# A change to a kernel

A Trainium2 kernel in raw Bass. Each change is traced through the code before it is run; then its result is given, and at the end why.

## The inputs

From the reference program:

~~~python
D_MODEL = 1024
BATCH = 1
SEQ = 256
DEPTH = 1
NSA_HEADS = 8
NSA_KV_GROUPS = 2
NSA_HEAD_DIM = 64
NSA_WIDTH = NSA_HEADS * NSA_HEAD_DIM
NSA_KV_WIDTH = NSA_KV_GROUPS * NSA_HEAD_DIM
CMP_LEN = 32
CMP_STRIDE = 16
CMP_HIDDEN = 256
SEL_BLOCK = 64
SEL_TOPN = 16
WINDOW = 512
Q_BLOCK = 128
ROPE_THETA = 500000.0
ROPE_DIM = NSA_HEAD_DIM // 4
RET_HEADS = 4
RET_QK_DIM = 128
RET_V_DIM = 256
RET_QK_WIDTH = RET_HEADS * RET_QK_DIM
RET_V_WIDTH = RET_HEADS * RET_V_DIM
RET_CHUNK = 128
RET_ROPE_BASE = 10000.0
RMS_EPS = 1e-6
GN_EPS = 1e-6
PROJ_SIZES = (
    NSA_WIDTH,
    NSA_KV_WIDTH,
    NSA_KV_WIDTH,
    NSA_KV_WIDTH,
    NSA_KV_WIDTH,
    NSA_KV_WIDTH,
    NSA_KV_WIDTH,
    NSA_HEADS * 3,
    NSA_WIDTH,
    RET_QK_WIDTH,
    RET_QK_WIDTH,
    RET_V_WIDTH,
    RET_V_WIDTH,
    D_MODEL,
    D_MODEL,
)
PROJ_TOTAL = sum(PROJ_SIZES)
N_MEM = 256
SSD_EXPAND = 2
D_INNER = SSD_EXPAND * D_MODEL
SSD_HEAD_DIM = 64
SSD_HEADS = D_INNER // SSD_HEAD_DIM
def setup_inputs(seed=0):
    out = dict(first_inputs(seed))
    for name, value in second_inputs(seed + 1).items():
        if name != "x":
            out[name + "_2"] = value
    return out
def setup_inputs(seed=0):
    import zlib
    import numpy as np
    out = dict(_drawn_inputs(seed))
    spreads = {}
    factors = {'b_nsa_gate': 3.271,
     'cmp_pe_k': 8.0,
     'cmp_pe_v': 6.053,
     'norm_mix_2': 2.699,
     'conv_b_2': 3.283,
     'ssd_norm_2': 3.26,
     'q_a_norm_2': 8.0,
     'kv_a_norm_2': 6.017,
     'norm_xattn_2': 8.0,
     'norm_mem_2': 8.0,
     'b_router_group_2': 29.56,
     'b_router_expert_2': 34.92,
     'norm_final_2': 7.885,
     'd_skip_2': 3.025,
     'norm_moe_2': 8.0}
    for name, (base, spread) in spreads.items():
        noise = np.random.default_rng([zlib.crc32(name.encode()), seed]).standard_normal(out[name].shape)
        drawn = base * np.exp(spread * noise) if base else spread * noise
        out[name] = jnp.asarray(drawn.astype(out[name].dtype))
    for name, factor in factors.items():
        out[name] = (out[name] * factor).astype(out[name].dtype)
    return out
~~~

## The kernel

This version passes the check below. Parts that the changes do not touch are left out, as marked.

~~~python
import numpy as np
import concourse.bass as bass
from concourse import mybir
from contextlib import ExitStack
P, TT, S, DM = 128, 2, 256, 1024
UW = 2048
NRAW, NSPL = 3, 3
EPS = 1e-6
TWO_PI = 6.283185307179586
PI_PARTS = (6.28125, 1.93500518798828125e-3, 3.019916050561733e-7)
NEXP = 32
TS = 32
NSLOT = 512
NOVER = (NSLOT - 1) // TS + 1
# ... lines 15 to 27 stand in the diff
               ("dt_b", 32), ("a_log", 32), ("d_skip", 32), ("b_rt", 36), ("w2k", 256), ("w2v", 128)):
    SMALL[_n] = (sum(w for _, w in SMALL.values()), _w)
# ... lines 30 to 33 left out
    def add(name, src, rows, cols, nk=4):
# ... lines 35 to 89 left out
def pair_plan():
    pairs = []
    for n in range(NEXP // 2):
        pairs.append(("e", n))
        if n in (3, 4, 5, 7, 9, 11, 13, 14):
            pairs.append(("o", len(pairs) - n - 1))
    return pairs
# ... lines 97 to 187 left out
def program(nc, x_d, mem_d, pos_d, cst_d, sml_d, dec_d, npost_d, nfin_d, w_d, ew_d, out_d):
# ... lines 189 to 191 left out
    NU = len(units)
# ... lines 193 to 196 left out
    PAIRS = pair_plan()
    NT = len(PAIRS)
    PLACE = [n + NEXP // 2 * (kind == "o") for kind, n in PAIRS]
# ... lines 200 to 202 left out
    with ctx:
        base = 16512
        def at(name, off, shape, dt=f32):
            n = 4 if dt != bf16 else 2
            size = n * int(np.prod(shape[1:]))
            assert off + size <= 229344, (name, off + size)
            return nc.alloc_sbuf_tensor_at(name, shape, dt, offset=off)
        KB = 1024
# ... lines 211 to 221 left out
        stat = at("stat", o, [P, 256]); o += KB
        ropt = at("ropt", o, [P, 8, TT * 16]); o += KB
        posi = at("posi", o, [P, TT], i32); o += 32
        A = o
# ... lines 226 to 228 left out
        C = lambda n: sub(CONST, cst, n)
        D = lambda n: sub(SMALL, sml, n)
        ident, tri, stri, ones = C("ident"), C("tri"), C("stri"), C("ones")
        a = A
        xn = at("xn", a, [P, TT, DM])
# ... lines 234 to 313 left out
        memt = at("memt", A + 8 * KB, [P, TT, DM])
        kx = at("kx", A + 16 * KB, [P, 8, S])
        vx = at("vx", A + 24 * KB, [P, TT, DM])
# ... lines 317 to 326 stand in the diff
            return t
# ... lines 328 to 333 stand in the diff
        cnt = small("cnt", [NEXP, P])
        flt = small("flt", [NEXP, P])
        tally = small("tally", [P, 2, NEXP])
        match = at("match", a[0], [P, NOVER, NEXP])
        mval = at("mval", a[0] + 2 * KB, [P, NOVER, NEXP])
        nfin = small("nfin", [P, DM])
# ... lines 340 to 342 left out
        codes = small("codes", [P, NPAIR, 4])
        upto = small("upto", [P, 4, NPAIR + 1])
        which_pair = small("which_pair", [P, 4, NPAIR])
        which_slot = at("which_slot", a[0], [P, 4, P])
        sT = small("sT", [P, 2, S], f32r)
        islot = small("islot", [P, P])
# ... lines 349 to 364 stand in the diff
        RSTD, NMAX, SUMS, RSUM, GF, CMAX, CSUM, CGATE, GATE, MISC = 32, 64, 80, 96, 112, 128, 144, 160, 192, 240
        CW, CB_ = SMALL["conv_w"][0], SMALL["conv_b"][0]
        MAXN = {("S", u): u + 1 for u in range(16)} | {("mS", u): 17 + u for u in range(16)} | {("xS", h): 33 + h for h in range(4)}
        ps = [ctx.enter_context(nc.psum_tensor(f"ps{i}", [P, 512], f32)) for i in range(8)]
        sems = {}
        def sem(name):
            if name not in sems:
                sems[name] = ctx.enter_context(nc.semaphore(name))
            return sems[name]
        raw_loaded = [sem(f"raw_loaded{i}") for i in range(NRAW)]
        hi_ready, lo_ready, weights_used = sem("hi_ready"), sem("lo_ready"), sem("weights_used")
# ... lines 376 to 390 left out
        def halves(v, do, sync, buf, hi, lo, k0, ready):
# ... lines 392 to 395 left out
            for j in range(2):
                b3 = buf[:, j, :].rearrange("p (c s) -> p c s", s=S)
                d = slice(k0 + 2 * j, k0 + 2 * j + 2)
                v.scalar_tensor_tensor(lo[:, d, :], b3, 0.5, hi[:, d, :].bitcast(f32), ALU.mult, ALU.subtract).then_inc(sem(ready), 1)
        MLA_FILL = [n for name in ("xbc1", "xbc2", "xbc3", "xbc4", "xbc5", "gm0", "gm1") for n in UNIT[name]]
        block = ctx.enter_context(nc.Block())
        ring_loaded = [sem(f"ring_loaded{i}") for i in range(NRING)]
        @block.sync
        def _(sp):
            further = {}
            for t in range(TT):
                sp.dma_start(x[:, t, :], x_d[:, t, :]).then_inc(sem(f"x{t}_loaded"), 16)
            sp.dma_start(cst[:, :], cst_d).then_inc(sem("cst_loaded"), 16)
            sp.dma_start(raw[:, 0, :], w_d[0]).then_inc(raw_loaded[0], 16)
            sp.dma_start(sml[:, :], sml_d).then_inc(sem("sml_loaded"), 16)
            sp.dma_start(posi[:, :], pos_d).then_inc(sem("pos_loaded"), 16)
            for n in range(1, NRAW):
                sp.dma_start(raw[:, n, :], w_d[n]).then_inc(raw_loaded[n], 16)
            with sp.Fori(1, NU // NRAW) as i:
                for j in range(NRAW):
                    sp.wait_ge(lo_ready, i * NRAW + (j + 1 - NRAW))
                    sp.dma_start(raw[:, j, :], w_d[bass.ds(i * NRAW + j, 1), :, :].rearrange("u p n -> (u p) n")).then_inc(raw_loaded[j], 16)
            for n in range(NU // NRAW * NRAW, NU):
                sp.wait_ge(lo_ready, n + 1 - NRAW)
                sp.dma_start(raw[:, n % NRAW, :], w_d[n]).then_inc(raw_loaded[n % NRAW], 16)
            sp.wait_ge(weights_used, UNIT["wp1"][-1] + 1)
# ... lines 422 to 432 stand in the diff
                    sp.wait_ge(sem(("first_used", "gu_full", "y_full")[which_part]), held + 1)
                dst = ring[n % NRING]
                if kind == "e":
                    sp.dma_start(dst, ew_d[3 * k + part]).then_inc(ring_loaded[n % NRING], 16)
                    continue
                if part == 0:
                    sp.wait_ge(sem("over_ready"), 1)
                    which = sp.value_load(overi[0:1, 0, k:k + 1], min_val=0, max_val=NEXP - 1)
                    more = sp.value_load(overi[0:1, 1, k:k + 1], min_val=0, max_val=1)
# ... lines 442 to 447 stand in the diff
                pool.wait_ge(hi_ready, value)
                for q in range(4):
                    c = slice(q * UW // 4, (q + 1) * UW // 4)
                    ins = pool.tensor_tensor(wlo[:, j, c], raw[:, j, c], whi[:, j, c].bitcast(f32), ALU.subtract)
                ins.then_inc(lo_ready, 1)
            with pool.Fori(0, NU // NSPL) as i:
                for j in range(NSPL):
                    lo(i * NSPL + (j + 1), j)
# ... lines 456 to 462 stand in the diff
            def hi_upto(last):
                while made[0] <= min(last, NU - 1):
# ... lines 465 to 468 left out
                    act.activation(whi[:, n % NSPL, :], raw[:, n % NRAW, :], ACT.Copy).then_inc(hi_ready, 1)
                    made[0] += 1
            def norm_squares(name, src, dst, tiles=range(TT)):
                for t in tiles:
                    act.activation(dst[:, t, :], src[:, t, :], ACT.Square, accum_out=stat[:, STAT[name] + t:STAT[name] + t + 1]).then_inc(sem("squares_" + name), 1)
            def hi_parts(name, nct, k0, gain=None, c0=0):
                for c in range(c0, nct):
# ... lines 476 to 478 left out
                    act.activation(xhi[:, k0 + c, :], pj(job)[:, c % 2 * S:c % 2 * S + S], ACT.Copy,
                                   scale=1.0 if gain is None else gain[:, c:c + 1]).then_inc(sem("xhi_ready"), 1)
# ... lines 481 to 506 left out
            act.activation(stat[:, 192:240], stat[:, 192:240], ACT.Tanh, scale=0.5).then_inc(sem("gates_tanh"), 1)
# ... lines 508 to 512 left out
            act.activation(xchi[:, :, :, :], xcf[:, :, :, :], ACT.Copy).then_inc(sem("xchi_ready"), 1)
            hi_upto(UNIT["w1v"][1] + 2)
            hi_upto(UNIT["zn"][1] + 2)
            def silu_gate(name, dst, c0):
                for j in range(2):
                    tanh_half((name, j), dst[:, c0 + 2 * j:c0 + 2 * j + 2, :]).then_inc(sem("tanh_" + name), 1)
            silu_gate("zn", znT, 0)
            act.wait_ge(sem("gelu_in"), 1)
            act.activation(hg[:, 2, :], hg[:, 1, :], ACT.Tanh, scale=0.7978845608028654).then_inc(sem("gelu_tanh"), 1)
# ... lines 522 to 526 left out
            def exps(S_, u, p_buf, sums, width0):
                act.wait_ge(sem("max_ready"), MAXN[(S_, u)])
                for t in range(TT):
                    c = slice(0, width0) if t == 0 else slice(width0, width0 + S)
                    k = 2 * (u % 8)
                    ins = act.activation(p_buf[:, c], pj((S_, u))[:, c], ACT.Exp, bias=stat[:, NMAX + k + t:NMAX + k + t + 1],
                                         accum_out=stat[:, sums + k + t:sums + k + t + 1])
# ... lines 534 to 540 left out
                exps("S", u, pr[:, u % 2, :], SUMS, P)
# ... lines 542 to 562 left out
            for t in range(TT):
                if t:
                    act.wait_ge(sem("squares_post"), 2)
                for i in range(2):
                    wait_full(act, (f"wo{i}", t))
                    k = STAT["post"] + 2 * t + i
                    act.activation(pr[:, i, :], pj((f"wo{i}", t))[:, :], ACT.Square, accum_out=stat[:, k:k + 1]).then_inc(sem("squares_post"), 1)
                act.wait_ge(sem("x1_ready"), t + 1)
                act.activation(xn[:, t, :], x[:, t, :], ACT.Square, accum_out=stat[:, STAT["u"] + t:STAT["u"] + t + 1]).then_inc(sem("squares_u"), 1)
            hi_upto(UNIT["wo1"][1] + 2)
            hi_parts("u", 8, 0, D("g_mix"))
            def conv_first(i):
                for j in range(2):
# ... lines 576 to 581 left out
                    for c in range(2):
                        k = 4 * i + 2 * j + c
                        act.activation(cv[:, j, c, :], pj(job)[:, c * S:c * S + S], ACT.Identity,
                                       scale=sml[:, CW + 72 + k:CW + 73 + k], bias=sml[:, CB_ + k:CB_ + k + 1]).then_inc(sem("conv_first"), 1)
# ... lines 586 to 589 left out
            for name, dst, w, junk, stat_, c0 in (("pa", pa, 416, 0, "qa", 32), ("pb", pb, 288, 384, "ck", 0)):
# ... lines 591 to 595 left out
                for t in range(TT):
                    wait_done(act, (name, t))
                    act.activation(qm[:, t, junk:junk + width], dst[:, t, c0:c0 + width], ACT.Square,
                                   accum_out=stat[:, STAT[stat_] + t:STAT[stat_] + t + 1]).then_inc(sem("squares_qa"), 1)
# ... lines 600 to 642 left out
            act.activation(dts[:, 5, 0:32], D("a_log"), ACT.Exp).then_inc(sem("dt_exp"), 1)
# ... lines 644 to 653 left out
            def scan_unit(n, half):
# ... lines 655 to 658 left out
                for j in range(2):
                    if n[0] == "z":
                        wait_full(act, (n, j))
                        act.activation(zt[:, j, 512 * k:512 * k + 512], pj((n, j))[:, :], ACT.Tanh, scale=0.5).then_inc(sem("tanh_z"), 1)
# ... lines 663 to 669 left out
            for i in range(8):
# ... lines 671 to 685 left out
                act.activation(yt[:, 1, :], zt[:, t, 512 * g:512 * g + 512], ACT.Square, accum_out=stat[:, STAT["y"] + i:STAT["y"] + i + 1]).then_inc(sem("squares_y"), 1)
# ... lines 687 to 695 left out
            for t in range(TT):
                hi_upto(UNIT["wp1"][1] + 1 + t)
                wait_done(act, ("wp1", t))
                act.activation(xn[:, t, :], x[:, t, :], ACT.Square, accum_out=stat[:, STAT["h"] + t:STAT["h"] + t + 1]).then_inc(sem("squares_h"), 1)
# ... lines 700 to 714 left out
            def cross_hi(h):
                wait_full(act, ("xO", h))
                act.activation(xhi[:, 8 + 2 * h:10 + 2 * h, :], pj(("xO", h))[:, :].rearrange("p (c s) -> p c s", s=S), ACT.Copy).then_inc(sem("xhi_ready"), 1)
# ... lines 718 to 733 left out
            for t in range(TT):
                wait_done(act, ("xo1", t))
# ... lines 736 to 748 stand in the diff
                act.activation(yhl[:, 0, :], ps[3][:, :], ACT.Copy, scale=w)
                act.activation(yhl[:, 1, :], ps[3][:, :], ACT.Copy, scale=w).then_inc(sem("y_hi_ready"), 1)
            for j in range(NT):
                silu(j)
                if j == 4:
                    act.wait_ge(sem("over_ready"), 1)
                    act.dma_start(nfin[:, :], nfin_d).then_inc(sem("nfin_loaded"), 16)
                if j == 0:
                    copy(("pT", 0), posT[:, :])
# ... lines 758 to 772 stand in the diff
            v = nc.vector
            steps = [0]
            hi_seen = [0]
            def do(ins):
                steps[0] += 1
                ins.then_inc(sem("dve_step"), 1)
            def sync():
                dve.wait_ge(sem("dve_step"), steps[0])
            def col(k, n=1):
                return stat[:, k:k + n]
            def inverse_roots(*items):
                w, m, t = ([col(MISC + k + i) for i in range(len(items))] for k in (6, 8, 10))
                for i, (dst, src, factor) in enumerate(items):
                    do(v.tensor_scalar(w[i], src, factor, EPS, ALU.mult, ALU.add))
                    do(v.tensor_scalar(m[i], src, -0.5 * factor, -0.5 * EPS, ALU.mult, ALU.add))
                sync()
                for i, (dst, _, _) in enumerate(items):
                    do(v.tensor_scalar(dst.bitcast(i32), w[i].bitcast(i32), -0.5, 1597463007.0, ALU.mult, ALU.add))
# ... lines 791 to 800 stand in the diff
                inverse_roots(*((col(k + RSTD + i), col(k + i), 1.0 / width) for i in range(n)))
            def norm_tile(name, src, dst, ready, t):
                dve.wait_ge(sem("squares_" + name), t + 1)
                rstd(name, 1, DM, t)
                k = STAT[name] + RSTD + t
                v.tensor_scalar(dst[:, t, :], src[:, t, :], col(k), None, ALU.mult).then_inc(sem(ready), 1)
# ... lines 807 to 840 left out
            v.tensor_copy(negb[:, :], C("negmask")).then_inc(sem("masks_ready"), 1)
            dve.wait_ge(sem("masks_ready"), 2)
            v.tensor_tensor(C("negmask"), tri, ident, ALU.subtract).then_inc(sem("masks_ready"), 1)
# ... lines 844 to 850 left out
                do(v.tensor_scalar(ang[:, 16 * t:16 * t + 16], C("invf"), col(MISC + t), None, ALU.mult))
# ... lines 852 to 870 left out
            v.tensor_scalar(D("conv_w"), D("conv_w"), 0.5, None, ALU.mult).then_inc(sem("conv_halved"), 1)
            v.tensor_scalar(D("conv_b"), D("conv_b"), 0.5, None, ALU.mult).then_inc(sem("conv_halved"), 1)
# ... lines 873 to 883 left out
            for t in range(TT):
                wait_done(dve, ("kv2", t))
                v.tensor_tensor(col(GATE + 24 * t, 24), nq[:, t, 1280:1304], D("b_gate"), ALU.add).then_inc(sem("gates_in"), 1)
# ... lines 887 to 896 left out
            for kv in range(2):
                pe_ = D("pe_k") if kv == 0 else D("pe_v")
                for j in range(2):
                    for g in range(2):
                        for late in range(2):
                            src = pj(("cT", 0))[64 * g:64 * g + 64, kv * S:kv * S + S].rearrange("p (c r) -> p r c", r=16)[:, j::2, late:late + 15]
                            dst = xcf[64 * j:64 * j + 64, kv, 8 * late:8 * late + 8, 15 * g:15 * g + 15]
# ... lines 904 to 907 left out
            v.tensor_tensor(xclo[:, :, :, :], xcf[:, :, :, :], xchi[:, :, :, :].bitcast(f32), ALU.subtract).then_inc(sem("xclo_ready"), 1)
# ... lines 909 to 944 left out
            v.tensor_tensor(cs[:, :, :], cs[:, :, :], col(CMAX, 16).unsqueeze(2).to_broadcast([P, 16, 15]), ALU.subtract).then_inc(sem("cmp_scores"), 1)
# ... lines 946 to 1005 left out
            def gated_parts(job, gate, k0, full, ready):
# ... lines 1007 to 1012 left out
                v.tensor_tensor(xlo[:, k0:k0 + 2, :], buf, xhi[:, k0:k0 + 2, :].bitcast(f32), ALU.subtract).then_inc(sem(ready), 1)
# ... lines 1014 to 1016 left out
                v.tensor_tensor(pT[:, h % 2, 0:S], pj(("A", h))[:, 0:S], decay[:, h, :], ALU.mult)
                release(v.tensor_tensor(pT[:, h % 2, S:S + P], pj(("A", h))[:, S:S + P], decay[:, h, 0:P], ALU.mult), ("A", h))
# ... lines 1019 to 1198 left out
            def seg_operand(q):
# ... lines 1200 to 1204 left out
                v.tensor_tensor(segR[:, q % 2, :].rearrange("p (h l) -> p h l", l=P), tri.unsqueeze(1).to_broadcast([P, 4, P]),
                                adt[:, t, h0:h0 + 4].unsqueeze(2).to_broadcast([P, 4, P]), ALU.mult).then_inc(sem("segR_ready"), 1)
# ... lines 1207 to 1226 left out
            def y_norm(g):
                dve.wait_ge(sem("squares_y"), 2 * g + 2)
                rstd("y", 2, 512, 2 * g)
                for t in range(TT):
                    d = zt[:, t, 512 * g:512 * g + 512]
                    v.tensor_scalar(d, d, col(STAT["y"] + RSTD + 2 * g + t), None, ALU.mult).then_inc(sem("y_ready"), 1)
            def state_operand(g):
# ... lines 1234 to 1236 left out
                v.tensor_tensor(xd[:, :].rearrange("p (h d) -> p h d", d=64), xtok[:, 0, 512 * g:512 * g + 512].rearrange("p (h d) -> p h d", d=64),
                                weight[:, 8 * g:8 * g + 8].unsqueeze(2).to_broadcast([P, 8, 64]), ALU.mult).then_inc(sem("xd_ready"), 1)
# ... lines 1239 to 1333 left out
            cross_weights(3)
            cross_lo(2)
# ... lines 1336 to 1341 stand in the diff
            release(v.tensor_tensor(R3(0, 36), pj(("rtt", 0))[:, 0:P].rearrange("p (t w) -> p t w", t=TT)[:, :, 0:36],
                                    D("b_rt").unsqueeze(1).to_broadcast([P, TT, 36]), ALU.add), ("rtt", 0))
# ... lines 1344 to 1361 left out
            v.tensor_tensor(rtl[:, 2, 0:8].rearrange("p (t w) -> p t w", t=TT), R3(0, 4), col(G0, 2).unsqueeze(2).to_broadcast([P, TT, 4]), ALU.subtract).then_inc(sem("router_arg"), 1)
# ... lines 1363 to 1375 left out
            v.tensor_tensor(rtl[:, 2, 8:10], col(E2, 2), col(E1, 2), ALU.subtract).then_inc(sem("router_arg"), 1)
            ALL4 = lambda t, w: t.unsqueeze(2).to_broadcast([P, 4, w])
            chosen = stat[:, NMAX + 4:NMAX + 12].rearrange("p (c x) -> p c x", c=2)[:, :, 2:4]
# ... lines 1379 to 1392 stand in the diff
            wait_done(dve, ("ds", 0))
            do(v.tensor_reduce(rank, prod[:, :, :, :].rearrange("p c t e -> p (c t) e"), AX.X, ALU.add))
            sync()
# ... lines 1396 to 1404 stand in the diff
            do(v.tensor_scalar(flt[:, :], cnt[:, :], float(TS), None, ALU.is_gt))
            for q in range(2, NSTEP + 1):
                sync()
                ins = v.scalar_tensor_tensor(flt[:, :], cnt[:, :], float(TS * q), flt[:, :], ALU.is_gt, ALU.add)
# ... lines 1409 to 1415 stand in the diff
            do(v.tensor_tensor(prod[:, :, :, :].rearrange("p c t e -> p (c t) e"), oh[:, :, :, :].rearrange("p c t e -> p (c t) e"),
                               tally[:, 0, :].unsqueeze(1).to_broadcast([P, 4, NEXP]), ALU.mult))
# ... lines 1418 to 1422 left out
            do(v.tensor_tensor(before_, before_, first_slot, ALU.subtract))
            sync()
            do(v.tensor_tensor(before_, before_, spill, ALU.mult))
            sync()
# ... lines 1427 to 1445 stand in the diff
            def owners(j):
                do(v.tensor_scalar(own[:, :], posT[:, :], -2.0 * TS * PLACE[j], C("slot"), ALU.add, ALU.is_equal))
                sync()
                v.tensor_tensor(sT[:, j % 2, :], own[:, 0:S], own[:, S:2 * S], ALU.add).then_inc(sem("owners_ready"), 1)
# ... lines 1450 to 1459 stand in the diff
                do(v.tensor_reduce(col(WG, 2), rtl[:, 2, 0:8].rearrange("p (t w) -> p t w", t=TT), AX.X, ALU.add))
                do(v.tensor_scalar(col(W1, 2), rtl[:, 2, 8:10], 1.0, None, ALU.add))
                do(v.scalar_tensor_tensor(upto[:, :, :], pair_first.unsqueeze(1).to_broadcast([P, 4, NPAIR + 1]), 2.0 * TS,
                                          ALL4(final, NPAIR + 1), ALU.mult, ALU.is_le))
# ... lines 1464 to 1475 left out
                dve.wait_ge(sem("islot_ready"), 1)
                v.tensor_tensor(which_slot[:, :, :], islot[:, :].unsqueeze(1).to_broadcast([P, 4, P]), ALL4(local, P), ALU.is_equal).then_inc(sem("which_ready"), 1)
# ... lines 1478 to 1490 left out
                do(v.tensor_tensor(mval[:, :, :], match[:, :, :], wide(C("iota")[:, 0:NEXP]), ALU.mult))
# ... lines 1492 to 1495 left out
            for j in range(NT):
# ... lines 1497 to 1504 stand in the diff
                    wait_full(dve, ("ws", 0))
                    release(v.tensor_copy(wslot[:, :], pj(("ws", 0))[:, 0:NPAIR]), ("ws", 0))
                    wait_done(dve, ("ws", 0))
# ... lines 1508 to 1526 stand in the diff
            def begin(job):
# ... lines 1528 to 1537 left out
            def parts(n, nk, nc_):
                pe.wait_ge(lo_ready, n + 1)
# ... lines 1540 to 1542 left out
            def tile_wait(after, first, k):
# ... lines 1544 to 1562 left out
            def gemm_unit_fm(name, part, hi, lo, k0=0, kt=8, after=None):
# ... lines 1564 to 1567 left out
                for c in range(nc_ // P):
# ... lines 1569 to 1571 left out
                    for k in range(nk):
                        cc = slice(c * P, c * P + P)
                        o_ = pj(job)[:, c % 2 * S:c % 2 * S + S]
                        tile_wait(after, c == 0, r0 + k)
                        first, last = r0 + k == 0 and c % 2 == 0, r0 + k == kt - 1
# ... lines 1577 to 1741 left out
            for h in range(4):
# ... lines 1743 to 1754 left out
                b, at_ = pj(("R", h)), pT[:, h % 2, :]
# ... lines 1756 to 1791 left out
            for c in range(8):
# ... lines 1793 to 1795 left out
                for k in range(2):
                    o_ = pj(job)[:, c % 2 * S:c % 2 * S + S]
# ... lines 1798 to 1979 left out
            for k in range(8):
                o_ = pj(("rt", 0))[0:36, 0:S]
# ... lines 1982 to 1989 left out
                ins = nc.tensor.transpose(pj(("rtt", 0))[:, 64 * t:64 * t + 36], lgt[:, t * P:t * P + P], ident[0:36, 0:36])
            end(ins, ("rtt", 0))
# ... lines 1992 to 2002 stand in the diff
            mm(b[:, 0:64], before, msum[:, :, :].rearrange("p t e -> p (t e)"), start=True, stop=False, skip_group_check=True)
            end(mm(b[:, 32:64], ones, msum[:, 0, :], start=False, stop=True, skip_group_check=True), ("ds", 0))
            begin(("cn", 0))
            for t in range(TT):
                ins = mm(pj(("cn", 0))[0:32, 0:P], msum[:, t, :], ones, start=t == 0, stop=t == 1)
# ... lines 2008 to 2014 stand in the diff
                ins = mm(pj(("od", 0))[:, 32 * k:32 * k + 32], flt[:, :], m[0:32, 0:32], start=k == 0, stop=k == 1, skip_group_check=True)
            end(ins, ("od", 0))
# ... lines 2017 to 2028 left out
            def unit(j, part, u):
                n = ENTRY[(j, part, u)]
                pe.wait_ge(ring_loaded[n % NRING], 16 * (n // NRING + 1))
                return ring[n % NRING].rearrange("p (k c) -> p k c", k=2 if part == 2 else 4)
            def act_transposed(j):
                pe.wait_ge(sem("gated"), j + 1)
                for f in range(2):
# ... lines 2036 to 2050 stand in the diff
            def down(j):
                wt = [unit(j, 2, u) for u in range(2)]
                pe.wait_ge(sem("aT_ready"), j + 1)
# ... lines 2054 to 2060 stand in the diff
                for b in range(4, 8):
                    pe.wait_ge(bank_done[b], TOTAL[b])
# ... lines 2063 to 2065 left out
            def combine(j):
                pe.wait_ge(sem("owners_ready"), j + 1)
                pe.wait_ge(sem("y_lo_ready"), j + 1)
                for t in range(TT):
                    for h in range(2):
                        ins = mm(ps[4 + 2 * t + h][:, :], sT[:, j % 2, t * P:t * P + P], yhl[:, h, :], start=False, stop=j == NT - 1)
                ins.then_inc(sem("combined"), 1)
            for j in range(NT):
# ... lines 2074 to 2081 stand in the diff
                if j == 1:
                    residual_in()
# ... lines 2084 to 2087 left out
def constants():
# ... lines 2089 to 2091 left out
    def put(name, a):
        o, w = CONST[name]
        c[:, o:o + w] = np.asarray(a, f).reshape(P, w)
# ... lines 2095 to 2106 left out
    ang = tok.astype(f)[:, :, None] * ret_inv
    put("rcos", np.cos(ang.astype(np.float64)))
# ... lines 2109 to 2115 stand in the diff
    return c, dec.astype(f)
def laid_out(inputs):
# ... lines 2118 to 2135 left out
    def put(name, v):
        o, width = SMALL[name]
        s[:, o:o + width] = np.broadcast_to(v, (P, width))
# ... lines 2139 to 2174 left out
~~~

## The check

Each version is built for the chip and then run in the instruction-level simulator with its race detector on. The run must end, and the outputs must be finite and agree with the reference within bounds. A version can fail by a data race, a semaphore race, a deadlock, NaN or inf, wrong values, a read of memory that it has not written, or a refusal by the build. The simulator fills memory that was never written with NaN and refuses most reads of bytes that still belong to an earlier tile.

## Change 1, to the kernel above

~~~diff
--- before.py
+++ after.py
@@ -15,13 +15,13 @@
 NPAIR = (NEXP + NOVER) // 2
 NSTEP = S // TS - 1
 FAR = 1048576.0
-NRING = 18
+NRING = 16
 SCAN_UNITS = ("z0", "z1", "z2", "z3", "gs0", "gs1")
 SCAN_FILL = ((("z1", 0), ("z1", 1)), (("z2", 0),), (("z2", 1), ("z3", 0)), (("z3", 1),), (("gs0", 0),), (("gs0", 1),), (("gs1", 0),), (("gs1", 1),))
 CONST = {}
 SMALL = {}
 for _n, _w in (("ident", 128), ("tri", 128), ("stri", 128), ("ones", 128), ("cmpmask", 30), ("cos", 16), ("sin", 16),
-               ("invf", 16), ("iota", 64), ("rcos", 128), ("rsin", 128), ("negmask", 128), ("slot", 1)):
+               ("invf", 16), ("iota", 64), ("rcos", 128), ("rsin", 128), ("negmask", 128), ("slot", 1), ("first", 24)):
     CONST[_n] = (sum(w for _, w in CONST.values()), _w)
 for _n, _w in (("g_pre", 8), ("g_mix", 8), ("g_xa", 8), ("g_mem", 8), ("g_moe", 8), ("g_ssd", 16), ("g_qa", 3),
                ("g_ckv", 2), ("conv_w", 96), ("conv_b", 24), ("pe_k", 16), ("pe_v", 16), ("b_gate", 24),
@@ -317,10 +317,13 @@
         qx = at("qx", A + 32 * KB, [P, 8, S])
         px = at("px", A + 40 * KB, [P, 2, 512])
         pxT = at("pxT", A + 44 * KB, [P, 2, 512])
-        a = [A + 8 * KB]
+        xnh = at("xnh", A + 8 * KB, [P, TT, DM], f32r)
+        xnl = at("xnl", A + 16 * KB, [P, TT, DM], f32r)
+        outp = at("outp", A + 8 * KB, [P, TT, DM])
+        a = [A + 24 * KB]
         def small(name, shape, dt=f32):
             size = (4 * int(np.prod(shape[1:])) + 31) // 32 * 32
-            if a[0] <= A + 40 * KB < a[0] + size:
+            if a[0] <= A + 56 * KB < a[0] + size:
                 a[0] = A + 80 * KB
             t = at(name, a[0], shape, dt)
             a[0] += size
@@ -328,6 +331,7 @@
         rtl = small("rtl", [P, 8, TT * 36])
         lgt = at("lgt", a[0], [36, S])
         sg = small("sg", [P, 256])
+        yhl = small("yhl", [P, 2, 512], f32r)
         oh = small("oh", [P, 2, TT, NEXP])
         msum = small("msum", [P, TT, NEXP])
         prod = small("prod", [P, 2, TT, NEXP])
@@ -349,16 +353,15 @@
         diag = at("diag", a[0], [P, 4, P])
         own = small("own", [P, 2 * S])
         wslot = small("wslot", [P, NPAIR])
-        hit = small("hit", [P, 4, 2 * TS])
-        pick = small("pick", [P, 2, TT, 2 * TS])
+        hit = small("hit", [P, 4, 2, 2 * TS])
+        pick = small("pick", [P, 2, TT, 4 * TS], f32r)
         posT = small("posT", [P, 2 * S])
-        xw = small("xw", [P, 2, 8, 2 * TS])
+        xw = at("xw", A, [P, 2, 8, 4 * TS])
         ac = small("ac", [2 * TS, 256])
         aT = small("aT", [P, 4 * TS])
-        yhl = small("yhl", [P, 2, 512], f32r)
-        slots = [A + (48 + 8 * i) * KB for i in range(4)]
+        slots = [A + (56 + 8 * i) * KB for i in range(3)]
         slots += [base + 8 * KB * i for i in (1, 2, 0)]
-        slots += [base + 8 * KB * i for i in (4, 7, 5, 8)] + [base + 80 * KB, base + 96 * KB, A + 40 * KB]
+        slots += [base + 8 * KB * i for i in (4, 7, 5, 8)] + [base + 80 * KB, base + 96 * KB]
         slots += [base + 8 * KB * i for i in (3, 6)] + [base + 72 * KB, base + 88 * KB]
         ring = [at(f"ring{i}", o, [P, UW])[:, :] for i, o in enumerate(slots)]
         STAT = {"x": 0, "post": 2, "u": 6, "qa": 8, "ck": 10, "y": 12, "mem": 20, "h": 22, "m": 24, "f": 26}
@@ -422,11 +425,11 @@
             for n, (j, part, u) in enumerate(RING):
                 kind, k = PAIRS[j]
                 k = 2 * k + u
-                if 4 <= n < 7:
-                    sp.wait_ge(lo_ready, NU - 6 + n)
-                if n == 7:
+                if 3 <= n < 6:
+                    sp.wait_ge(lo_ready, NU - 5 + n)
+                if n == 6:
                     sp.wait_ge(weights_used, NU - 1)
-                if n == 14:
+                if n == 12:
                     sp.wait_ge(weights_used, NU)
                 if n >= NRING:
                     held, which_part, _ = RING[n - NRING]
@@ -442,6 +445,10 @@
                     further[k] = (which, more)
                 which, more = further[k]
                 sp.dma_start(dst, ew_d[bass.ds(which * 3 + part, 1), :, :].rearrange("u p n -> (u p) n"), cond=more > 0).then_inc(ring_loaded[n % NRING], 16)
+            for i in range(2):
+                d = slice(512 * i, 512 * i + 512)
+                sp.wait_ge(sem("out_ready"), i + 1)
+                sp.dma_start(out_d[:, 0, d], outp[:, 0, d]).then_inc(sem("out_stored"), 16)
         @block.gpsimd
         def _(pool):
             def lo(value, j):
@@ -456,7 +463,7 @@
             for n in range(NU // NSPL * NSPL, NU):
                 lo(n + 1, n % NSPL)
             pool.wait_ge(sem("mn_ready"), 2)
-            nc.gpsimd.iota(islot[:, :], [[TS, 2], [0, 2], [1, TS]], base=0, channel_multiplier=0, allow_small_or_imprecise_dtypes=True).then_inc(sem("islot_ready"), 1)
+            nc.gpsimd.iota(islot[:, :], [[0, 2], [1, 2 * TS]], base=0, channel_multiplier=0, allow_small_or_imprecise_dtypes=True).then_inc(sem("islot_ready"), 1)
         @block.scalar
         def _(act):
             made = [0]
@@ -736,13 +743,15 @@
                 act.activation(xn[:, t, :], x[:, t, :], ACT.Square, accum_out=stat[:, STAT["m"] + t:STAT["m"] + t + 1]).then_inc(sem("squares_m"), 1)
             hi_upto(UNIT["xo1"][1] + 2)
             hi_parts("m", 8, 0, D("g_moe"))
+            for t in range(TT):
+                act.activation(xnh[:, t, :], xn[:, t, :], ACT.Copy).then_inc(sem("xnh_ready"), 1)
             act.wait_ge(sem("router_arg"), 1)
             act.activation(rtl[:, 2, 0:8], rtl[:, 2, 0:8], ACT.Exp).then_inc(sem("router_exp"), 1)
             act.wait_ge(sem("router_arg"), 2)
             act.activation(rtl[:, 2, 8:10], rtl[:, 2, 8:10], ACT.Exp).then_inc(sem("router_exp"), 1)
             def silu(j):
                 act.wait_ge(sem("gu_full"), j + 1)
-                act.activation(sg[:, :], ps[0][:, 0:256], ACT.Silu).then_inc(sem("silu_ready"), 1)
+                act.activation(sg[0:2 * TS, :], ps[0][0:2 * TS, 0:256], ACT.Silu).then_inc(sem("silu_ready"), 1)
             def y_hi(j):
                 act.wait_ge(sem("y_full"), j + 1)
                 w = wslot[:, PLACE[j]:PLACE[j] + 1]
@@ -758,15 +767,16 @@
                     wait_done(act, ("ws", 0))
                 y_hi(j)
             act.wait_ge(sem("combined"), NT)
-            for t in range(TT):
-                for h in range(2):
-                    k = STAT["f"] + 2 * t + h
-                    act.activation(xn[:, t, 512 * h:512 * h + 512], ps[4 + 2 * t + h][:, :], ACT.Square, accum_out=stat[:, k:k + 1]).then_inc(sem("squares_f"), 1)
-            for t in range(TT):
-                for i in range(2):
-                    d = slice(512 * i, 512 * i + 512)
-                    act.wait_ge(sem("out_ready"), 2 * t + i + 1)
-                    act.dma_start(out_d[:, t, d], xn[:, t, d]).then_inc(sem("out_stored"), 16)
+            junk = (outp[:, 0, 0:512], outp[:, 0, 512:1024], posT[:, :], own[:, :])
+            for k in range(4):
+                act.activation(junk[k], ps[4 + k][:, :], ACT.Square, accum_out=stat[:, STAT["f"] + k:STAT["f"] + k + 1]).then_inc(sem("squares_f"), 1)
+            act.wait_ge(sem("final_roots"), 1)
+            for i in range(2):
+                d = slice(512 * i, 512 * i + 512)
+                act.wait_ge(sem("gained"), i + 1)
+                act.activation(outp[:, 1, d], outp[:, 1, d], ACT.Copy, scale=stat[:, STAT["f"] + RSTD + 1:STAT["f"] + RSTD + 2]).then_inc(sem("last_ready"), 1)
+                act.wait_ge(sem("last_ready"), i + 1)
+                act.dma_start(out_d[:, 1, d], outp[:, 1, d]).then_inc(sem("out_stored"), 16)
             act.wait_ge(sem("out_stored"), 64)
         @block.vector
         def _(dve):
@@ -791,10 +801,10 @@
                 sync()
                 for _ in range(3):
                     for i, (dst, _, _) in enumerate(items):
-                        do(v.scalar_tensor_tensor(t[i], dst, m[i], dst, ALU.mult, ALU.mult))
+                        do(v.tensor_scalar(t[i], dst, dst, m[i], ALU.mult, ALU.mult))
                     sync()
                     for i, (dst, _, _) in enumerate(items):
-                        do(v.scalar_tensor_tensor(dst, t[i], 1.5, dst, ALU.add, ALU.mult))
+                        do(v.tensor_scalar(dst, t[i], 1.5, dst, ALU.add, ALU.mult))
                     sync()
             def rstd(name, n, width, extra=0):
                 k = STAT[name] + extra
@@ -1336,6 +1346,9 @@
             cross_lo(3)
             residual("xo", "m", "mn_ready")
             lo_parts("m", 8, 0, D("g_moe"))
+            for t in range(TT):
+                dve.wait_ge(sem("xnh_ready"), t + 1)
+                v.tensor_tensor(xnl[:, t, :], xn[:, t, :], xnh[:, t, :].bitcast(f32), ALU.subtract).then_inc(sem("xnl_ready"), 1)
             R3 = lambda k, w, o=0: rtl[:, k, :].rearrange("p (t w) -> p t w", t=TT)[:, :, o:o + w]
             copy(("rt", 0), lgt[:, :], rows=slice(0, 36), cols=slice(0, S))
             wait_full(dve, ("rtt", 0))
@@ -1379,14 +1392,16 @@
             first_slot, rank, spill, main, final, before_, local = (choice[:, k, :] for k in range(7))
             by_choice = lambda m: m.rearrange("p (c t) -> p c t", c=2)
             do(v.tensor_scalar(by_choice(first_slot), chosen, float(TS), None, ALU.mult))
-            def pick_rows(j, at_):
-                do(v.tensor_tensor(hit[:, :, :], C("iota").unsqueeze(1).to_broadcast([P, 4, 2 * TS]), ALL4(at_, 2 * TS), ALU.is_equal))
-                sync()
-                v.tensor_tensor(pick[:, j % 2, :, :], hit[:, 0:2, :], hit[:, 2:4, :], ALU.add).then_inc(sem("pick_ready"), 1)
-            def rows_out(j):
-                dve.wait_ge(sem("gathered"), j + 1)
-                v.tensor_tensor(xw[:, j % 2, :, :], ps[1][:, :].rearrange("p (k s) -> p k s", k=8),
-                                D("g_moe").unsqueeze(2).to_broadcast([P, 8, 2 * TS]), ALU.mult).then_inc(sem("rows_ready"), 1)
+            def pick_rows(g, at_, n=2):
+                do(v.tensor_tensor(hit[:, :, 0:n, :], C("iota").unsqueeze(1).unsqueeze(1).to_broadcast([P, 4, n, 2 * TS]),
+                                   at_.rearrange("p n c -> p c n").unsqueeze(3).to_broadcast([P, 4, n, 2 * TS]), ALU.is_equal))
+                sync()
+                v.tensor_tensor(pick[:, g % 2, :, :].rearrange("p t (n s) -> p t n s", n=2), hit[:, 0:2, :, :], hit[:, 2:4, :, :], ALU.add).then_inc(sem("pick_ready"), 1)
+            def rows_out(g, half):
+                dve.wait_ge(sem("gathered"), 2 * g + half + 1)
+                k = slice(4 * half, 4 * half + 4)
+                v.tensor_tensor(xw[:, g % 2, k, :], ps[1 + half][:, :].rearrange("p (k s) -> p k s", k=4),
+                                D("g_moe")[:, k].unsqueeze(2).to_broadcast([P, 4, 4 * TS]), ALU.mult).then_inc(sem("rows_ready"), 1)
             wait_full(dve, ("ds", 0))
             release(v.tensor_tensor(prod[:, :, :, :].rearrange("p c t e -> p c (t e)"), oh[:, :, :, :].rearrange("p c t e -> p c (t e)"),
                                     pj(("ds", 0))[:, 0:64].unsqueeze(1).to_broadcast([P, 2, 64]), ALU.mult), ("ds", 0))
@@ -1396,9 +1411,11 @@
             do(v.tensor_tensor(main, rank, first_slot, ALU.add))
             do(v.tensor_scalar(spill, rank, float(TS), None, ALU.is_ge))
             sync()
-            do(v.scalar_tensor_tensor(local, spill, FAR, main, ALU.mult, ALU.add))
-            sync()
-            pick_rows(0, local)
+            do(v.scalar_tensor_tensor(codes[:, 0, :], spill, FAR, main, ALU.mult, ALU.add))
+            sync()
+            do(v.tensor_scalar(codes[:, 1, :], codes[:, 0, :], -2.0 * TS, None, ALU.add))
+            sync()
+            pick_rows(0, codes[:, 0:2, :])
             wait_full(dve, ("cn", 0))
             release(v.tensor_copy(cnt[:, :], pj(("cn", 0))[0:32, 0:P]), ("cn", 0))
             wait_done(dve, ("cn", 0))
@@ -1409,7 +1426,8 @@
                 if q < NSTEP:
                     do(ins)
             ins.then_inc(sem("more_ready"), 1)
-            rows_out(0)
+            rows_out(0, 0)
+            rows_out(0, 1)
             wait_full(dve, ("od", 0))
             release(v.tensor_copy(tally[:, :, :], pj(("od", 0))[:, 0:64].rearrange("p (a e) -> p a e", a=2)), ("od", 0))
             wait_done(dve, ("od", 0))
@@ -1427,19 +1445,16 @@
             do(v.tensor_tensor(final, before_, main, ALU.add))
             sync()
             pair_first = C("iota")[:, 0:NPAIR + 1]
-            do(v.scalar_tensor_tensor(codes[:, :, :], pair_first[:, 0:NPAIR].unsqueeze(2).to_broadcast([P, NPAIR, 4]), -2.0 * TS,
-                                      final.unsqueeze(1).to_broadcast([P, NPAIR, 4]), ALU.mult, ALU.add))
+            do(v.tensor_tensor(codes[:, :, :], final.unsqueeze(1).to_broadcast([P, NPAIR, 4]),
+                               C("first").unsqueeze(2).to_broadcast([P, NPAIR, 4]), ALU.subtract))
             for i in range(4):
                 ins = v.tensor_scalar(diag[:, i, :], ident, choice[:, 4, i:i + 1], None, ALU.mult)
             ins.then_inc(sem("diag_ready"), 1)
             sync()
-            pick_rows(1, codes[:, PLACE[1], :])
+            pick_rows(1, codes[:, 2:4, :])
             def gate(j):
                 dve.wait_ge(sem("silu_ready"), j + 1)
-                for u in range(2):
-                    g = slice(64 * u, 64 * u + TS)
-                    ins = v.tensor_tensor(ac[TS * u:TS * u + TS, :], sg[g, :], ps[0][64 * u + TS:64 * u + 2 * TS, 0:256], ALU.mult)
-                ins.then_inc(sem("gated"), 1)
+                v.tensor_tensor(ac[:, :], sg[0:2 * TS, :], ps[0][2 * TS:4 * TS, 0:256], ALU.mult).then_inc(sem("gated"), 1)
             def act_copy(j):
                 dve.wait_ge(sem("aT_full"), j + 1)
                 v.tensor_copy(aT[:, :], ps[0][:, 256:256 + 4 * TS]).then_inc(sem("aT_ready"), 1)
@@ -1450,10 +1465,9 @@
             def y_lo(j):
                 dve.wait_ge(sem("y_hi_ready"), j + 1)
                 for b in range(2):
-                    for u in range(2):
-                        mine, other = slice(64 * u + TS * b, 64 * u + TS * b + TS), slice(64 * u + TS * (1 - b), 64 * u + TS * (1 - b) + TS)
-                        ins = v.scalar_tensor_tensor(yhl[other, b, :], ps[3][mine, :], wslot[mine, PLACE[j]:PLACE[j] + 1],
-                                                     yhl[mine, b, :].bitcast(f32), ALU.mult, ALU.subtract)
+                    mine, other = slice(2 * TS * b, 2 * TS * b + 2 * TS), slice(2 * TS * (1 - b), 2 * TS * (1 - b) + 2 * TS)
+                    ins = v.scalar_tensor_tensor(yhl[other, b, :], ps[3][mine, :], wslot[mine, PLACE[j]:PLACE[j] + 1],
+                                                 yhl[mine, b, :].bitcast(f32), ALU.mult, ALU.subtract)
                 ins.then_inc(sem("y_lo_ready"), 1)
             def slot_weights():
                 dve.wait_ge(sem("router_exp"), 2)
@@ -1497,8 +1511,8 @@
                 if j:
                     y_lo(j - 1)
                 gate(j)
-                if j + 1 < NT:
-                    rows_out(j + 1)
+                if j + 2 - j % 2 < NT:
+                    rows_out(j // 2 + 1, j % 2)
                 act_copy(j)
                 if j == 0:
                     slot_weights()
@@ -1508,19 +1522,25 @@
                     further()
                     wait_done(dve, ("pT", 0))
                 owners(j)
-                if j + 2 < NT:
-                    pick_rows(j + 2, codes[:, PLACE[j + 2], :])
+                if j % 2 and j + 3 < NT:
+                    pick_rows(j // 2 + 2, codes[:, j + 3:j + 5, :])
             y_lo(NT - 1)
             dve.wait_ge(sem("nfin_loaded"), 16)
+            dve.wait_ge(sem("combined"), NT)
             k = STAT["f"]
-            for t in range(TT):
-                dve.wait_ge(sem("squares_f"), 2 * t + 2)
+            dve.wait_ge(sem("squares_f"), 1)
+            for i in range(2):
+                d = slice(512 * i, 512 * i + 512)
+                v.tensor_tensor(outp[:, 1, d], ps[6 + i][:, :], nfin[:, d], ALU.mult).then_inc(sem("gained"), 1)
+            dve.wait_ge(sem("squares_f"), 4)
+            for t in range(TT):
                 do(v.tensor_tensor(col(k + RSTD + t), col(k + 2 * t), col(k + 2 * t + 1), ALU.add))
-                sync()
-                inverse_roots((col(k + RSTD + t), col(k + RSTD + t), 1.0 / DM))
-                for i in range(2):
-                    d = slice(512 * i, 512 * i + 512)
-                    v.scalar_tensor_tensor(xn[:, t, d], ps[4 + 2 * t + i][:, :], col(k + RSTD + t), nfin[:, d], ALU.mult, ALU.mult).then_inc(sem("out_ready"), 1)
+            sync()
+            inverse_roots(*((col(k + RSTD + t), col(k + RSTD + t), 1.0 / DM) for t in range(TT)))
+            for i in range(2):
+                d = slice(512 * i, 512 * i + 512)
+                ins = v.scalar_tensor_tensor(outp[:, 0, d], ps[4 + i][:, :], col(k + RSTD), nfin[:, d], ALU.mult, ALU.mult)
+                ins.then_inc(sem("out_ready"), 1)
         @block.tensor
         def _(pe):
             mm = nc.tensor.matmul
@@ -1992,11 +2012,16 @@
             pe.wait_ge(sem("pairs_ready"), 1)
             pe.wait_ge(sem("masks_ready"), 3)
             before = C("negmask")
-            def gather(j):
-                pe.wait_ge(sem("pick_ready"), j + 1)
-                for k in range(8):
+            def gather(g, half):
+                pe.wait_ge(sem("pick_ready"), g + 1)
+                if g == half == 0:
+                    pe.wait_ge(sem("xnl_ready"), 2)
+                out = ps[1 + half]
+                for k in range(4 * half, 4 * half + 4):
+                    o_ = out[:, 4 * TS * (k % 4):4 * TS * (k % 4) + 4 * TS]
                     for t in range(TT):
-                        ins = mm(ps[1][:, 2 * TS * k:2 * TS * k + 2 * TS], xn[:, t, k * P:k * P + P], pick[:, j % 2, t, :], start=t == 0, stop=t == 1)
+                        mm(o_, xnh[:, t, k * P:k * P + P], pick[:, g % 2, t, :], start=t == 0, stop=False)
+                        ins = mm(o_, xnl[:, t, k * P:k * P + P], pick[:, g % 2, t, :], start=False, stop=t == 1)
                 ins.then_inc(sem("gathered"), 1)
             begin(("ds", 0))
             b = pj(("ds", 0))
@@ -2008,7 +2033,8 @@
             end(ins, ("cn", 0))
             for b in range(4):
                 pe.wait_ge(bank_done[b], TOTAL[b])
-            gather(0)
+            gather(0, 0)
+            gather(0, 1)
             pe.wait_ge(sem("more_ready"), 1)
             begin(("od", 0))
             for k, m in enumerate((before, ident)):
@@ -2036,15 +2062,16 @@
                     ins = nc.tensor.transpose(ps[0][:, 256 + 2 * TS * f:256 + 2 * TS * f + 2 * TS], ac[:, f * P:f * P + P], ident[0:2 * TS, 0:2 * TS])
                 ins.then_inc(sem("aT_full"), 1)
             def gate_up(j):
-                pe.wait_ge(sem("rows_ready"), j + 1)
                 for part in range(2):
+                    pe.wait_ge(sem("rows_ready"), 2 * (j // 2) + part + 1)
                     wt = [unit(j, part, u) for u in range(2)]
                     for k in range(4):
                         first, last = part == k == 0, part == 1 and k == 3
                         for u in range(2):
                             for h in range(2):
-                                q = TS * (2 * u + h)
-                                ins = mm(ps[0][q:q + TS, 0:256], xw[:, j % 2, 4 * part + k, TS * u:TS * u + TS], wt[u][:, k, 256 * h:256 * h + 256], start=first, stop=last)
+                                q = TS * (2 * h + u)
+                                s = 2 * TS * (j % 2) + TS * u
+                                ins = mm(ps[0][q:q + TS, 0:256], xw[:, j // 2 % 2, 4 * part + k, s:s + TS], wt[u][:, k, 256 * h:256 * h + 256], start=first, stop=last)
                     if part == 0:
                         ins.then_inc(sem("first_used"), 1)
                 ins.then_inc(sem("gu_full"), 1)
@@ -2054,7 +2081,7 @@
                 for k in range(2):
                     for u in range(2):
                         for h in range(2):
-                            q = TS * (2 * u + h)
+                            q = TS * (2 * h + u)
                             ins = mm(ps[3][q:q + TS, :], aT[:, 2 * TS * k + TS * u:2 * TS * k + TS * u + TS], wt[u][:, k, 512 * h:512 * h + 512], start=k == 0, stop=k == 1)
                 ins.then_inc(sem("y_full"), 1)
             def residual_in():
@@ -2074,8 +2101,8 @@
                 gate_up(j)
                 if j == 0:
                     code_rows()
-                if j + 1 < NT:
-                    gather(j + 1)
+                if j + 2 - j % 2 < NT:
+                    gather(j // 2 + 1, j % 2)
                 act_transposed(j)
                 if j == 0:
                     weights_of_slots()
@@ -2109,7 +2136,8 @@
     put("rsin", np.sin(ang.astype(np.float64)))
     put("invf", np.tile(f(10000.0) ** (-np.arange(16, dtype=f) / f(16)), (P, 1)))
     put("iota", np.tile(np.arange(64), (P, 1)))
-    put("slot", p % TS + TS * (p // 64))
+    put("slot", p % (2 * TS))
+    put("first", np.tile([2 * TS * (n + NEXP // 2 * (kind == "o")) for kind, n in pair_plan()], (P, 1)))
     diff = np.arange(S)[None, :] - p[:, None]
     log_g = np.log(1.0 - 2.0 ** (-5.0 - np.arange(4)))
     dec = np.where(diff[:, None, :] >= 0, np.exp(np.maximum(diff, 0)[:, None, :] * log_g[None, :, None]), 0.0) * 128 ** -0.5
~~~

### Trace

1. Hunks in order.
- `NRING` 18 to 16; a new constant `first`, 24 wide.
- `xnh`, `xnl`, `outp` at A+8/16/8 KB; smalls start at A+24 KB with their boundary at A+56 KB. `yhl` moves, `hit` and `pick` grow, `xw` moves to A, slot list shortened.
- SP: wait thresholds renumbered; two output stores on `out_ready`.
- Pool: `islot` pattern.
- ACT: `xnh` copies, `silu` on 64 rows, a new tail with `final_roots`, `gained`, `last_ready`.
- DVE: root iterations, `xnl`, `pick_rows`, `rows_out`, `codes`, `gate`, `y_lo`, tail.
- PE: `gather(g, half)` into banks 1 and 2, `gate_up` and `down` row order.
- Constants `slot` and `first`.

2. Ring. The slot list is 3 + 3 + 4 + 2 + 4 = 16. Index 3 is base+8 KB and waits `lo_ready` at NU-2; the old index 4 waited NU-6+4 = NU-2 for the same bytes. Index 6 is base+32 KB at NU-1, old index 7. Index 12 is base+24 KB at NU, old index 14. Every threshold follows its bytes.

3. Space. From A+24 KB the visible smalls add up as 2304 + 1024 + 4096 + 512 + 256 + 512 + 512 + 512 + 256 + 4096 + 384 + 416 + 384 + 2048 + 512 + 2048 + 96 + 2048 + 2048 + 2048 + 1024 + 512 = 27648 of 32768 bytes. Three lines (340 to 342) are left out, so 5120 bytes remain for them; on overflow `small` jumps to A+80 KB, as it already could. `match` plus `mval` (4 KB) still coincide with `nfin`. No refusal is visible.

4. Does `xw` at A destroy `xn` too early? `xw` is 2*8*128*4 = 8 KB, exactly `xn`. `rows_out(0, 0)` waits `gathered` 1. That needs `gather(0, 0)`, which waits `xnl_ready` 2, and each `xnl` waited on `xnh_ready`. PE's transposes of `xn` precede the gather in PE's in-order matmuls. The wait on `xnl_ready` closes it.

5. Are old tenants of A+8 to A+56 gone? `memt`, `kx`, `vx`, `px` serve cross attention, which ends before the `xo` residual; `xnh` follows `hi_parts("m", ...)`, `xnl` follows `residual("xo", ...)`, and `islot` waits `mn_ready` 2. What earlier lived at A+48 is left out; the old code loaded a ring slot there after `wp1`.

6. Gather schedule. Before the loop `pick_ready` reaches 2. PE at j=0: `gate_up` waits `rows_ready` 1 then 2, then `gather(1, 0)` refills bank 1, already read. j=1: `gather(1, 1)` fills bank 2. j=2 waits `rows_ready` 3 and 4, which DVE gives at its j=0 and j=1; `gather(2, 0)` waits `pick_ready` 3, given at DVE j=1. Last: DVE j=19 does `pick_rows(11, codes[:, 22:24, :])`, PE j=20 and 21 gather g=11, j=22 does none. `pick[0]` rewritten at j=1 follows `gathered` 2. `xw` half g+1 follows `gate(j)`, hence `gu_full`. Counts agree.

7. Could `od`, `pT` or `ws` live in bank 2? The wait on `TOTAL[b]` for b in 0..3 stands before `begin(("od", 0))`. If `TOTAL` counts every job, a later job there would have blocked the passing code. The bank map itself is left out.

8. Index sense. `NPAIR` is 48/2 = 24 and `NT` is 16 + 8 = 24. `codes[:, j]` is `final` minus 64*PLACE[j]; for g=0 it is, where `spill` is 0, `main` and `main`-64, which match pairs e0 and e1 (`spill` adds `FAR` to both). `q = TS * (2 * h + u)` puts gate on rows 0:64 and up on 64:128, matching `gate`. Down puts h on the halves, so `y_lo` writes each remainder to the opposite half, and `slot` p%64 with `islot` f%64 agree.

9. Operands. `hit` has three free dims, within three 3-D patterns. In `y_lo` the two SBUF inputs `wslot[mine]` and `yhl[mine]` start in one quadrant. `tensor_scalar(t[i], dst, dst, m[i], ...)` has two fp32 pointer scalars, and the second form gives (t+1.5)*dst, the same value as before. `pick` in f32r holds 0 or 1 exactly, and `xnh` + `xnl` carry `xn`.

10. DVE tail. `combined` NT, then `squares_f` 1, then `outp[:, 1, d]` from `ps[6]` and `ps[7]`, each incrementing `gained`. Is ACT off those banks? ACT's squares run banks 4, 5, 6, 7, and only bank 4 is known done. Nothing orders ACT's read of bank 6 with DVE's. The Trainium skill's PSUM page counts a ScalarE read against a VectorE read of one bank and quadrant as a collision. Whether the check's detector flags two reads is not shown. This stays a possible fault.

11. Junk writes: `posT` and `own` are overwritten by ACT after `combined` NT, which PE reached only after `owners_ready` NT. `outp` covers `xnh`, whose last reader, g=11, precedes that in PE. Closed.

12. ACT tail semaphores. After its four squares ACT executes `act.wait_ge(sem("final_roots"), 1)`. Who increments `final_roots`? DVE's new lines: the two `gained` products increment `gained`; the two sums go through `do`, which increments `dve_step`; `sync()` waits; `inverse_roots(...)` uses only `do` and `sync`; the last loop has `ins.then_inc(sem("out_ready"), 1)`. SP and PE add no such increment. The name appears on one printed line only, the wait, and it is new with this diff, so unchanged omitted lines of the passing kernel have no cause to raise it. `sem(name)` simply creates a fresh semaphore, and it stays 0.

13. Follow it. `squares_f` reaches 4, DVE finishes, `out_ready` reaches 2, and SP stores `outp[:, 0, ...]`, bringing `out_stored` to 32. ACT sits at 0 >= 1, never scales `outp[:, 1, d]`, never issues its two DMAs, and never reaches `out_stored` 64. No other engine can release it.

14. Weighing. The missing increment stops ACT on every schedule. The unordered reads of banks 6 and 7 by ACT and DVE come slightly earlier in time, but are a fault only if the detector treats read against read as a conflict. The forecast is a hang at the `final_roots` wait, with a bank conflict as the lesser alternative.

Verdict before the run: it deadlocks (chance of passing: 3 in 100).

### Result

The version failed with a data race.

~~~text
PsumBankConflict: PSUM bank conflict (core 0): DVE READ(ps6) and the earlier Activation READ(ps6) both use PSUM bank 6, partitions 0-31, and nothing orders them: the earlier instruction is Activation instruction #527 and engine DVE is only synchronized with Activation instructions through #525.
Prior Instruction I-2567 : ACT Activation out=[dt.float32@posT_153_set:[[512, 128], [1, 512]], dt.float32@stat_59_set+28:[[256, 128], [1, 1]]] in=[dt.float32@ps6_set:[[512, 128], [1, 512]], 0, 1, 0] func=ActivationFunctionType.Square  update:S[squares_f]++1
Current Instruction I-4747 : DVE TensorTensor wait:S[squares_f]>=1 out=[dt.float32@outp_125_set+1024:[[2048, 128], [1, 512]]] in=[dt.float32@ps6_set:[[512, 128], [1, 512]], dt.float32@nfin_138_set:[[1024, 128], [1, 512]]] op=AluOpType.mult  update:S[gained]++1
~~~

## Trying a fix

Step 10 found it: Activation #527 squares bank 6 as k=2, while `squares_f` 1 orders DVE only through #525, k=0, bank 4. DVE needs count `3 + i` for `ps[6 + i]`. Step 12's `final_roots` wait needs a raised semaphore; `out_ready` 1 follows the roots' last `sync()`.

~~~diff
--- before.py
+++ after.py
@@ -771,5 +771,5 @@
             for k in range(4):
                 act.activation(junk[k], ps[4 + k][:, :], ACT.Square, accum_out=stat[:, STAT["f"] + k:STAT["f"] + k + 1]).then_inc(sem("squares_f"), 1)
-            act.wait_ge(sem("final_roots"), 1)
+            act.wait_ge(sem("out_ready"), 1)
             for i in range(2):
                 d = slice(512 * i, 512 * i + 512)
@@ -1529,7 +1529,7 @@
             dve.wait_ge(sem("combined"), NT)
             k = STAT["f"]
-            dve.wait_ge(sem("squares_f"), 1)
             for i in range(2):
                 d = slice(512 * i, 512 * i + 512)
+                dve.wait_ge(sem("squares_f"), 3 + i)
                 v.tensor_tensor(outp[:, 1, d], ps[6 + i][:, :], nfin[:, d], ALU.mult).then_inc(sem("gained"), 1)
             dve.wait_ge(sem("squares_f"), 4)
~~~

ACT's squares take banks 4 to 7 in order, so counts 3 and 4 release banks 6 and 7 to DVE. `out_ready` 1 comes from a DVE product issued after the roots were waited for, and DVE needs nothing from ACT beyond `squares_f` 4, so no cycle forms. Four stores still bring `out_stored` to 64. The remaining risk is wrong values, since the comparison with the reference has not yet been reached. Chance of passing: 90 in 100.

The patched version passed the check.

The run confirms the two edits together; neither was run alone, so the hang at `final_roots` was never seen, and the patched version was not run on a chip. It cures the conflict with a wait per bank. It gives up DVE's `outp[:, 1, d]` products beside ACT's square of bank 5, the `ps[7]` product beside the square of bank 6, and the separate `final_roots` signal: ACT's scaling now also waits for DVE's first `outp[:, 0, d]` product.

## Why change 1 failed

The deciding rule is in the Trainium skill's PSUM page: two engines may not access one bank and quadrant at once, reads against reads included. The check enforces it as a missing order. `combined` orders ACT and DVE after PE, but not against each other.

In the earlier kernel DVE waited `squares_f` at 2t + 2 before reading the banks of tile t, so banks 6 and 7 came after all four squares.

On a chip an overlap would harm: the page measured ScalarE read with VectorE read as `PSUM_COLLISION`, mostly with wrong data. Whether these two reads would overlap there is not run.

The trace in hindsight. Step 10 found the very pair but left it open with "Whether the check's detector flags two reads is not shown", and step 14 therefore ranked it below the hang. That was the error: the PSUM page names this pairing, and the check lists a data race among its failures. Step 14's words "are a fault only if the detector treats read against read as a conflict" are false too: the unordered pair breaks the rule whatever the detector does. The lack of order holds on every schedule, and neither read needs ACT to get past its wait on `final_roots`.

Steps 12 and 13 hold by the printed code: no printed line raises `final_roots`. The first run stopped earlier, so that hang was not run. The patched version does not have it, since ACT waits on `out_ready` there.

To carry over. When a wait count on one engine's chain of accesses to PSUM banks is lowered, match it to the bank that the other engine accesses next: accesses of one bank and quadrant by two engines need an order between them, reads against reads included.
